# Expert-loop PSUM plan: the eight combine chunks spread over seven banks, selection output moved, waits on `added` narrowed to the banks reused

A Trainium2 kernel in raw Bass, reviewed for correctness before it was run.

## The reference

~~~python
import math
import jax, jax.numpy as jnp
from jax import lax
import numpy as np
D_MODEL = 1024
BATCH = 1
SEQ = 256
DEPTH = 1
DEC_BATCH = 8
DEC_SEQ = 1
PAST_LEN = 2048
PAGE_SIZE = 128
D_CONV = D_MODEL
CONV_W = 3
D_SSM = D_MODEL
SSM_H = 16
SSM_GROUPS = D_SSM // SSM_H
STATE_N = 64
DT_MIN = 0.001
DT_MAX = 0.1
N_EXPERTS = 64
TOP_K = 8
N_ROUTE_GROUPS = 8
TOPK_GROUPS = 4
D_EXPERT = 256
D_SHARED = 256
ROUTED_SCALE = 2.5
LN_EPS = 1e-5
ALPHA = (2.0 * DEPTH) ** 0.25
BETA = (8.0 * DEPTH) ** -0.25
D_IN = 3 * D_CONV + D_SSM + 2 * D_MODEL
kernel_name = "hybrid_shortconv_s5_moe_decode_step"
F32 = jnp.float32
def layer_norm(x, g, b):
    xf = x.astype(F32)
    mu = jnp.mean(xf, axis=-1, keepdims=True)
    var = jnp.mean(jnp.square(xf - mu), axis=-1, keepdims=True)
    y = (xf - mu) * lax.rsqrt(var + LN_EPS) * g.astype(F32) + b.astype(F32)
    return y.astype(x.dtype)
def short_conv(u, prev, w):
    L = u.shape[1]
    full = jnp.concatenate([prev.astype(u.dtype), u], axis=1)
    y = full[:, 0:L] * w[0]
    for k in range(1, CONV_W):
        y = y + full[:, k:k + L] * w[k]
    return y, full[:, L:]
def ssm_discretize(a_re, a_im, log_dt):
    dt = jnp.exp(log_dt.astype(F32))[:, None]
    ar = a_re.astype(F32)
    ai = a_im.astype(F32)
    mag = jnp.exp(ar * dt)
    lr = mag * jnp.cos(ai * dt)
    li = mag * jnp.sin(ai * dt)
    den = ar * ar + ai * ai
    fr = ((lr - 1.0) * ar + li * ai) / den
    fi = (li * ar - (lr - 1.0) * ai) / den
    return lr, li, fr, fi
def ssm_combine(e1, e2):
    a1r, a1i, b1r, b1i = e1
    a2r, a2i, b2r, b2i = e2
    return (a2r * a1r - a2i * a1i,
            a2r * a1i + a2i * a1r,
            a2r * b1r - a2i * b1i + b2r,
            a2r * b1i + a2i * b1r + b2i)
def ssm_branch(u, h0r, h0i, a_re, a_im, log_dt, b_re, b_im, c_re, c_im, d_skip):
    bsz, L, _ = u.shape
    uf = u.astype(F32)
    ug = uf.reshape(bsz, L, SSM_GROUPS, SSM_H)
    lr, li, fr, fi = ssm_discretize(a_re, a_im, log_dt)
    br = b_re.astype(F32)
    bi = b_im.astype(F32)
    bbr = fr[..., None] * br - fi[..., None] * bi
    bbi = fr[..., None] * bi + fi[..., None] * br
    xr = jnp.einsum('blgh,gnh->blgn', ug, bbr)
    xi = jnp.einsum('blgh,gnh->blgn', ug, bbi)
    h0r = h0r.astype(F32)
    h0i = h0i.astype(F32)
    xr = xr.at[:, 0].add(lr * h0r - li * h0i)
    xi = xi.at[:, 0].add(lr * h0i + li * h0r)
    ar = jnp.broadcast_to(lr, (1, L) + lr.shape)
    ai = jnp.broadcast_to(li, (1, L) + li.shape)
    _, _, hr, hi = lax.associative_scan(ssm_combine, (ar, ai, xr, xi), axis=1)
    y = (jnp.einsum('blgn,ghn->blgh', hr, c_re.astype(F32))
         - jnp.einsum('blgn,ghn->blgh', hi, c_im.astype(F32)))
    y = y.reshape(bsz, L, D_SSM) + d_skip.astype(F32) * uf
    return y, hr[:, -1], hi[:, -1]
def moe_ffn(x, w_router, router_bias, w_gate, w_up, w_down, ws_gate, ws_up, ws_down):
    bsz, L, D = x.shape
    t = x.reshape(-1, D)
    scores = jax.nn.sigmoid(t.astype(F32) @ w_router.astype(F32))
    biased = scores + router_bias.astype(F32)
    grp = biased.reshape(-1, N_ROUTE_GROUPS, N_EXPERTS // N_ROUTE_GROUPS)
    grp_score = jnp.sum(lax.top_k(grp, 2)[0], axis=-1)
    _, gidx = lax.top_k(grp_score, TOPK_GROUPS)
    gmask = jnp.sum(jax.nn.one_hot(gidx, N_ROUTE_GROUPS, dtype=F32), axis=-2)
    emask = jnp.repeat(gmask, N_EXPERTS // N_ROUTE_GROUPS, axis=-1)
    _, eidx = lax.top_k(jnp.where(emask > 0, biased, -jnp.inf), TOP_K)
    w = jnp.take_along_axis(scores, eidx, axis=-1)
    w = w / jnp.sum(w, axis=-1, keepdims=True) * ROUTED_SCALE
    comb = jnp.sum(jax.nn.one_hot(eidx, N_EXPERTS, dtype=F32) * w[..., None], axis=-2)
    h = jax.nn.silu(jnp.einsum('td,edf->tef', t, w_gate)) * jnp.einsum('td,edf->tef', t, w_up)
    routed = jnp.einsum('tef,efd->td', h * comb[..., None].astype(h.dtype), w_down)
    shared = (jax.nn.silu(t @ ws_gate) * (t @ ws_up)) @ ws_down
    return (routed + shared).reshape(bsz, L, D)
def hybrid_layer(x, conv_prev, h0r, h0i, p):
    split_at = [D_CONV, 2 * D_CONV, 3 * D_CONV, 3 * D_CONV + D_SSM, 3 * D_CONV + D_SSM + D_MODEL]
    proj = x @ p['w_in'] + p['b_in']
    bg, cg, xc, us, ga, gb = jnp.split(proj, split_at, axis=-1)
    conv_out, conv_new = short_conv(cg * xc, conv_prev, p['conv_w'])
    ya = (bg * conv_out) @ p['w_conv_out']
    ys, hr, hi = ssm_branch(us, h0r, h0i, p['a_re'], p['a_im'], p['log_dt'],
                            p['ssm_b_re'], p['ssm_b_im'], p['ssm_c_re'], p['ssm_c_im'], p['ssm_d'])
    z = jax.nn.gelu(ys).astype(x.dtype)
    glu = z * jax.nn.sigmoid(z @ p['w_glu'] + p['b_glu'])
    yb = glu @ p['w_ssm_out']
    m = jax.nn.sigmoid(ga) * ya + jax.nn.sigmoid(gb) * yb
    x = layer_norm(ALPHA * x + m @ p['w_o'], p['ln1_g'], p['ln1_b'])
    f = moe_ffn(x, p['w_router'], p['router_bias'], p['w_gate'], p['w_up'], p['w_down'],
                p['ws_gate'], p['ws_up'], p['ws_down'])
    x = layer_norm(ALPHA * x + f, p['ln2_g'], p['ln2_b'])
    return x, conv_new, hr, hi
def run_trunk(x, conv_st, re_st, im_st, params):
    convs, res, ims = [], [], []
    for l in range(DEPTH):
        p = {k: v[l] for k, v in params.items()}
        x, c, r, i = hybrid_layer(x, conv_st[l], re_st[l], im_st[l], p)
        convs.append(c)
        res.append(r)
        ims.append(i)
    return x, jnp.stack(convs), jnp.stack(res), jnp.stack(ims)
def setup_inputs(seed: int = 0) -> dict:
    key = jax.random.key(seed)
    ks = jax.random.split(key, 33)
    nrm = lambda k, s, sc: jax.random.normal(k, s, F32) * sc
    L_ = DEPTH
    n_idx = jnp.arange(STATE_N, dtype=F32)
    return {
        'x_prompt': nrm(ks[0], (BATCH, SEQ, D_MODEL), 1.0),
        'x_sample': nrm(ks[1], (DEC_BATCH, DEC_SEQ, D_MODEL), 1.0),
        'state_conv': nrm(ks[2], (L_, DEC_BATCH, CONV_W - 1, D_CONV), 0.5),
        'state_ssm_re': nrm(ks[3], (L_, DEC_BATCH, SSM_GROUPS, STATE_N), 0.5),
        'state_ssm_im': nrm(ks[4], (L_, DEC_BATCH, SSM_GROUPS, STATE_N), 0.5),
        'w_in': nrm(ks[5], (L_, D_MODEL, D_IN), D_MODEL ** -0.5),
        'b_in': nrm(ks[6], (L_, D_IN), 0.02),
        'conv_w': nrm(ks[7], (L_, CONV_W, D_CONV), CONV_W ** -0.5),
        'w_conv_out': nrm(ks[8], (L_, D_CONV, D_MODEL), D_CONV ** -0.5),
        'a_re': -0.5 * jnp.exp(nrm(ks[9], (L_, SSM_GROUPS, STATE_N), 0.01)),
        'a_im': math.pi * n_idx + nrm(ks[10], (L_, SSM_GROUPS, STATE_N), 0.01),
        'log_dt': jax.random.uniform(ks[11], (L_, SSM_GROUPS), F32, math.log(DT_MIN), math.log(DT_MAX)),
        'ssm_b_re': nrm(ks[12], (L_, SSM_GROUPS, STATE_N, SSM_H), (2.0 * SSM_H) ** -0.5),
        'ssm_b_im': nrm(ks[13], (L_, SSM_GROUPS, STATE_N, SSM_H), (2.0 * SSM_H) ** -0.5),
        'ssm_c_re': nrm(ks[14], (L_, SSM_GROUPS, SSM_H, STATE_N), STATE_N ** -0.5),
        'ssm_c_im': nrm(ks[15], (L_, SSM_GROUPS, SSM_H, STATE_N), STATE_N ** -0.5),
        'ssm_d': nrm(ks[16], (L_, D_SSM), 1.0),
        'w_glu': nrm(ks[17], (L_, D_SSM, D_SSM), D_SSM ** -0.5),
        'b_glu': nrm(ks[18], (L_, D_SSM), 0.02),
        'w_ssm_out': nrm(ks[19], (L_, D_SSM, D_MODEL), D_SSM ** -0.5),
        'w_o': nrm(ks[20], (L_, D_MODEL, D_MODEL), BETA * D_MODEL ** -0.5),
        'ln1_g': 1.0 + nrm(ks[21], (L_, D_MODEL), 0.02),
        'ln1_b': nrm(ks[22], (L_, D_MODEL), 0.02),
        'w_router': nrm(ks[23], (L_, D_MODEL, N_EXPERTS), D_MODEL ** -0.5),
        'router_bias': nrm(ks[24], (L_, N_EXPERTS), 0.01),
        'w_gate': nrm(ks[25], (L_, N_EXPERTS, D_MODEL, D_EXPERT), D_MODEL ** -0.5),
        'w_up': nrm(ks[26], (L_, N_EXPERTS, D_MODEL, D_EXPERT), D_MODEL ** -0.5),
        'w_down': nrm(ks[27], (L_, N_EXPERTS, D_EXPERT, D_MODEL), BETA * D_EXPERT ** -0.5),
        'ws_gate': nrm(ks[28], (L_, D_MODEL, D_SHARED), D_MODEL ** -0.5),
        'ws_up': nrm(ks[29], (L_, D_MODEL, D_SHARED), D_MODEL ** -0.5),
        'ws_down': nrm(ks[30], (L_, D_SHARED, D_MODEL), BETA * D_SHARED ** -0.5),
        'ln2_g': 1.0 + nrm(ks[31], (L_, D_MODEL), 0.02),
        'ln2_b': nrm(ks[32], (L_, D_MODEL), 0.02),
    }
def reference(x_prompt, x_sample, state_conv, state_ssm_re, state_ssm_im,
              w_in, b_in, conv_w, w_conv_out, a_re, a_im, log_dt,
              ssm_b_re, ssm_b_im, ssm_c_re, ssm_c_im, ssm_d, w_glu, b_glu, w_ssm_out, w_o,
              ln1_g, ln1_b, w_router, router_bias, w_gate, w_up, w_down,
              ws_gate, ws_up, ws_down, ln2_g, ln2_b):
    params = {
        'w_in': w_in, 'b_in': b_in, 'conv_w': conv_w, 'w_conv_out': w_conv_out,
        'a_re': a_re, 'a_im': a_im, 'log_dt': log_dt,
        'ssm_b_re': ssm_b_re, 'ssm_b_im': ssm_b_im, 'ssm_c_re': ssm_c_re, 'ssm_c_im': ssm_c_im,
        'ssm_d': ssm_d, 'w_glu': w_glu, 'b_glu': b_glu, 'w_ssm_out': w_ssm_out, 'w_o': w_o,
        'ln1_g': ln1_g, 'ln1_b': ln1_b, 'w_router': w_router, 'router_bias': router_bias,
        'w_gate': w_gate, 'w_up': w_up, 'w_down': w_down,
        'ws_gate': ws_gate, 'ws_up': ws_up, 'ws_down': ws_down,
        'ln2_g': ln2_g, 'ln2_b': ln2_b,
    }
    bsz = x_prompt.shape[0]
    zero_conv = jnp.zeros((DEPTH, bsz, CONV_W - 1, D_CONV), x_prompt.dtype)
    zero_ssm = jnp.zeros((DEPTH, bsz, SSM_GROUPS, STATE_N), F32)
    y_prompt, conv_p, re_p, im_p = run_trunk(x_prompt, zero_conv, zero_ssm, zero_ssm, params)
    y_sample, conv_s, re_s, im_s = run_trunk(x_sample, state_conv, state_ssm_re, state_ssm_im, params)
    return (y_prompt, y_sample, conv_p, re_p, im_p, conv_s, re_s, im_s)
_drawn_inputs = setup_inputs
def setup_inputs(seed=0):
    import zlib
    import numpy as np
    out = dict(_drawn_inputs(seed))
    spreads = {}
    factors = {'a_re': 8.0, 'b_glu': 7.341, 'ln2_g': 2.892, 'ln2_b': 2.741}
    for name, (base, spread) in spreads.items():
        noise = np.random.default_rng([zlib.crc32(name.encode()), seed]).standard_normal(out[name].shape)
        drawn = base * np.exp(spread * noise) if base else spread * noise
        out[name] = __import__('jax').numpy.asarray(drawn.astype(out[name].dtype))
    for name, factor in factors.items():
        out[name] = (out[name] * factor).astype(out[name].dtype)
    return out
~~~

## The kernel before

This version passed the check below.

Parts that the change does not touch are left out, as marked.

~~~python
from contextlib import ExitStack
import numpy as np
import concourse.bass as bass
from concourse import mybir
ALU = mybir.AluOpType
ACT = mybir.ActivationFunctionType
AX = mybir.AxisListType
F32 = mybir.dt.float32
I32 = mybir.dt.int32
BF16 = mybir.dt.bfloat16
F32R = mybir.dt.float32r
P = 128
D = 1024
KC = D // P
LP = 256
NS = 8
T = LP + NS
G, H, N = 64, 16, 64
NT = G * N // P
PB = P // 32
SEG = 64
NSEG = LP // SEG
SS = NS // NSEG
ROW = SEG + SS
HC = KC // 2
E = 64
F = 256
FC = F // P
TOPK, RG, TOPG = 8, 8, 4
EG = E // RG
ROUTED_SCALE = 2.5
EPS = 1e-5
ALPHA = 2.0 ** 0.25
TC = 3
US, CG, XC, BG, GA, GB, CONV, GLU, SSM, OUT = (i * KC for i in range(10))
STRIPS = 10 * KC
RING = 4
UNIT = 2
UNITS = NT // UNIT
TURN_AT = 6
X_FROM = CG + 4
Y_FIRST = 6
Y_AFTER = {51: (0, Y_FIRST), 55: (Y_FIRST, KC)}
GELU_AFTER = [52, 52, 53, 53, 54, 54, 55, 55]
X_PARTS = 4
V_BIN = 0
V_BGLU = V_BIN + 6 * KC
V_CW = V_BGLU + KC
V_D = V_CW + 3 * KC
V_LN = V_D + KC
V_ARE = V_LN + 4 * KC
V_AIM = V_ARE + NT
V_LDT = V_AIM + NT
V_RB = V_LDT + NT
NV = V_RB + E
EXP_C = [1.0 / 5040, 1.0 / 720, 1.0 / 120, 1.0 / 24, 1.0 / 6, 0.5, 1.0, 1.0]
LN2_HI, LN2_LO = 0.693359375, -2.12194440e-4
PI2_A, PI2_B, PI2_C = 6.28125, 1.9350051879882812e-03, 3.0199159819567e-07
MAGIC = 12582912.0
GONE = -1e30
# ... lines 61 to 69 left out
def build(nc, x_t, w_front, vecs, b_sm, c_sm, h0, conv_state, w_router, w_gu, w_dn,
          o_y, o_conv_p, o_conv_s, o_ssm_p, o_ssm_s):
    with ExitStack() as ctx:
        def sb(name, shape, dt=F32):
            return ctx.enter_context(nc.sbuf_tensor(name, shape, dt))
        def sem(name):
            return ctx.enter_context(nc.semaphore(name))
        def carve(flat, *shapes):
            at, out = 0, []
            for shape in shapes:
                n = int(np.prod(shape))
                names = "abcd"[:len(shape)]
                v = flat[:, at:at + n].rearrange(f"p ({' '.join(names)}) -> p {' '.join(names)}", **{m: k for m, k in zip(names, shape)})
                out.append(v)
                at += n
            assert at <= flat.shape[1], (at, flat.shape)
            return out
        SL = 64
        SLOTS = 4
        PAIRS = E // 2
        BIG = float(1 << 20)
        GU_BANK = 0
        SUM_BANKS = (1, 7, 4, 5)
        SUMS = len(SUM_BANKS)
        MEAN_BANK, SQUARE_BANK = (4, 2), (5, 6)
        SHARED_BANKS = (7, 4, 5, 1)
        TOTAL_BANK = 3
        LAST_BANKS = (3, 6, 1, 7, 0, 5, 4, 3)
        vec = sb("vec", [P, NV])
        ident = sb("ident", [P, P])
        ones = sb("ones", [P, P])
        tri = sb("tri", [P, P])
        tri16 = sb("tri16", [P, P], BF16)
        ones16 = sb("ones16", [P, P], BF16)
        mu = sb("mu", [P, 3, T])
        sml = sb("sml", [P, 24, NT])
        cst = sb("cst", [P, KC, 2, NS])
        rounds = sb("rounds", [P, 2], I32)
        idx = sb("idx", [P, 2], mybir.dt.uint32)
# ... lines 109 to 132 left out
        scores, rt = carve(xg.rearrange("p k s -> p (k s)"), (TC, E), (4, TC, E))
        top8, cmp, before, scores_t = carve(x_rows, (TC, RG, 8), (TC, RG, RG), (RG, RG), (2 * P,))
        gu_5, = carve(ring[:].rearrange("p s k m -> p (s k m)"), (KC, 2 * F))
        dn_4, = carve(bgb[:].rearrange("p k t -> p (k t)"), (FC, D))
        dn_5, = carve(us[:].rearrange("p k t -> p (k t)"), (FC, D))
        dn_7, = carve(xcb[:].rearrange("p k t -> p (k t)"), (FC, D))
        SLOT_PAIRS = ((4, 5), (0, 1), (2, 3))
        DOWN_PAIRS = ((4, 5), (0, 1), (2, 3), (7, 5), (0, 1), (2, 3))
        gu = [gu_ring[:, i] for i in range(SLOTS)] + [gu_4, gu_5]
        dn = [dn_ring[:, i] for i in range(SLOTS)] + [dn_4, dn_5, dn_6, dn_7]
        val_flat, pos, s_flat, iota, pk_flat, small, group, token_no = carve(
            xT[:].rearrange("p k t -> p (k t)"), (TC * E * 3,), (TC, E), (2 * TC * SL,), (2, SL), (TC * E // 2,), (64,), (3, TC, RG), (T,))
        val, = carve(val_flat.bitcast(BF16), (TC, E, 2, 3))
        S, = carve(s_flat.bitcast(BF16), (2, TC, 2 * SL))
        pk, = carve(pk_flat.bitcast(BF16), (TC, E))
        wr_g = y_flat[:, D:D + KC * E].rearrange("p (k e) -> p k e", k=KC)
        HT = T - P
        logits_t = y_flat[:, D + KC * E:D + KC * E + HT]
        sw_last, channel_sum, both_sums = carve(xT[:].rearrange("p k t -> p (k t)"), (T,), (T,), (T,))
        four_sums, two_sums = carve(gu_4.rearrange("p k f -> p (k f)"), (HC, T), (2, T))
        meta, dest, gain, row_sum, gain_sum, mean_gain, row_bias = carve(sml[:].rearrange("p a t -> p (a t)"), (2, 2), (2, 1), (2, 1), (2, 1), (1,), (1,), (1,))
        r_, x1, sq = xcb[:], cgb[:], us[:]
        acc = x1
        POOL_SQUARES = 4
        strip_sums, weight_sum = (sml[:].rearrange("p a t -> p (a t)")[:, a:b] for a, b in ((0, KC * KC), (2 * NT, 2 * NT + KC)))
        tok = [P, P, NS]
        x_dram = nc.dram_tensor("x_rows_dram", [T, D], F32, kind="Internal").ap()
# ... lines 160 to 162 left out
        psum = ctx.enter_context(nc.psum_tensor("banks", [P, 8, 512], F32))
        X_BANKS = (psum[:, 0:2], psum[:, 2:4], psum[:, 4:6])
# ... lines 165 to 238 left out
        dn_in = [sem(f"dn_slot{i}_loaded") for i in range(8)]
        dve_idx = sem("dve_idx")
        shifted = sem("positions_shifted")
        select_ready = sem("select_ready")
# ... lines 243 to 268 left out
        combined = sem("combined")
        added = sem("added")
        y_ready = sem("y_ready")
        stored = sem("stored")
# ... lines 273 to 286 left out
        with nc.Block() as block:
            PER_TURN = 6
            TURNS = (PAIRS - 2) // PER_TURN
            MORE = (6, 5, 5, 6)
            MOST = TURNS + sum(MORE)
            assert 2 + PER_TURN * TURNS == PAIRS and len(MORE) == T // SL
            def n_turns(eng):
                eng.wait_ge(lists_ready, 1)
                return eng.value_load(rounds[0:1, 0:1], min_val=TURNS, max_val=MOST)
            QUARTERS = 4
            SHARED_AT = (None, (0, 1), (2,), (3,), (4,), (5,), (6, 7))
            @block.sync
            def _(sp):
# ... lines 300 to 318 left out
                for n in range(RING, STRIPS):
# ... lines 320 to 328 left out
                    if n == GLU + 2:
# ... lines 330 to 333 left out
                        sp.dma_start(wr, w_router).then_inc(router_loaded, 16)
                    if n > GLU + 2 and (len(pieces) > 1 or n == STRIPS - 1):
                        kind, e, s, h = pieces.pop(0)
                        if s == 4 and h == 0:
# ... lines 338 to 358 left out
                def refill(it, slots, downs, experts):
                    for h, through in enumerate((gu_mid, gu_done)):
                        sp.wait_ge(through, it + 1)
                        for s, e in zip(slots, experts):
                            sp.dma_start(gu[s][:, HC * h:HC * h + HC], w_gu[bass.ds(e, 1), :, HC * 2 * F * h:HC * 2 * F * (h + 1)].rearrange("o p f -> (o p) f")).then_inc(gu_in[s][h], 16)
                    sp.wait_ge(dn_done, it + 1)
                    for s, e in zip(downs, experts):
                        if s is not None:
                            sp.dma_start(dn[s], w_dn[bass.ds(e, 1)].rearrange("o p f -> (o p) f")).then_inc(dn_in[s], 16)
                sp.wait_ge(lists_ready, 1)
                refills = sp.value_load(rounds[0:1, 1:2], min_val=TURNS - 1, max_val=MOST - 1)
                for it in range(5):
                    refill(it, SLOT_PAIRS[it % 3], DOWN_PAIRS[(it + 3) % 6] if it else (None, 5), [2 * it + 6, 2 * it + 7])
                with sp.Fori(0, refills) as q:
                    for k in range(5, 5 + PER_TURN):
                        refill(q * PER_TURN + k, SLOT_PAIRS[k % 3], DOWN_PAIRS[(k + 3) % 6], [(q * (2 * PER_TURN) + (2 * k + 6 + j)) % E for j in range(2)])
                for h in range(KC // 2):
                    sp.wait_ge(y_ready, 2 * h + 2)
# ... lines 377 to 381 left out
            def _(pool):
# ... lines 383 to 420 left out
                pool.memset(pk, 0.0).then_inc(constants_ready, 1)
                pool.memset(val[:, :, :, 1, 2], 0.0).then_inc(constants_ready, 1)
                for c in range(TC):
                    pool.memset(val[:, c, :, 1, 1], float(P * c)).then_inc(constants_ready, 1)
                pool.wait_ge(iotas_ready, 3)
                pool.tensor_copy(val[:, :, :, 1, 0], tokid[:, 0:1].rearrange("p (c o) -> p c o", o=1).broadcast_to([P, TC, E])).then_inc(constants_ready, 1)
                pool.iota(token_no, pattern=[[1, T]], base=1, channel_multiplier=0, allow_small_or_imprecise_dtypes=True).then_inc(numbers_ready, 1)
                pool.wait_ge(rows_stored, 16 * TC)
# ... lines 429 to 447 left out
                last = pool.snap(turns * (PER_TURN * KC) + 1)
                pool.wait_ge(added, last)
                chosen = pool.snap(turns * PER_TURN + 3)
                pool.wait_ge(selected, chosen)
# ... lines 452 to 462 left out
            def _(act):
# ... lines 464 to 540 left out
                for n in range(KC):
                    act.activation(acc[:, n], x1[:, n], ACT.Copy, scale=ALPHA).then_inc(acc_ready, 1)
                def visit(it, u, first=False, last=False):
                    act.wait_ge(gu_done, it + 1)
                    if first:
# ... lines 546 to 576 left out
            def _(dve):
# ... lines 578 to 581 left out
                V = vec
                a_re, a_im, ldt = (V[:, c:c + NT] for c in (V_ARE, V_AIM, V_LDT))
                S_ = [sml[:, i] for i in range(24)]
# ... lines 585 to 606 left out
                do(dve.tensor_scalar(sin_, t1, 3.1415925, -3.1415925, ALU.min, ALU.max))
                do(dve.scalar_tensor_tensor(t2, sin_, -1.0, sin_, ALU.mult, ALU.max))
                st.did(dve.tensor_scalar(cos_, t2, -1.0, 1.5707963267948966, ALU.mult, ALU.add))
                st.settle()
# ... lines 611 to 644 left out
                while m < SEG:
# ... lines 646 to 659 left out
                    do(dve.tensor_scalar(ws, t2, 2.0, None, ALU.mult))
                    vc, vs, wc, ws = wc, ws, (S_[16] if wc is S_[14] else S_[14]), (S_[17] if ws is S_[15] else S_[15])
                    m *= 2
                carry_re, carry_im = S_[20], S_[21]
# ... lines 664 to 676 left out
                def turned_back(c, r):
                    for j in range(2):
# ... lines 679 to 681 left out
                        nth = 4 * c + 2 * r + j
                        banks = X_BANKS[nth % 3]
                        with_cos, with_sin = ((0, 3), (2, 1))[r]
                        if c > 1 and r == 0:
                            dve.wait_ge(xt_made, k - 3)
                        dve.wait_ge(bx_ready, nth + 1)
                        dve.tensor_tensor(half_prod(k, with_cos), by_segments(banks[:, :, 0:LP]), ct, ALU.mult)
                        last = dve.tensor_tensor(half_prod(k, with_sin), by_segments(banks[:, :, 0:LP]), sn, ALU.mult)
                        if r == 1:
                            last.then_inc(demod_done, 1)
                        s_in = xt[:, r, :, at, SEG:ROW]
                        dve.tensor_tensor(s_in, s_in, samples(banks[:, :, LP:T]), ALU.add).then_inc(bx_used, 1)
                for c in range(KC):
                    for r in range(2):
# ... lines 696 to 777 left out
                do(dve.tensor_tensor(bgb[:], bgb[:], gab, ALU.mult))
                do(dve.tensor_reduce(mu[:, 2], xT[:].rearrange("p k t -> p t k"), AX.X, ALU.add))
                do(dve.tensor_scalar(mu[:, 2], mu[:, 2], ALPHA, None, ALU.mult))
                dve.wait_ge(z_ready, KC)
# ... lines 782 to 785 left out
                def sum_weights(n):
                    dve.wait_ge(slot_loaded[n % RING], strip_count(n))
                    dve.tensor_reduce(strip_sums.rearrange("p (n k) -> p n k", n=KC)[:, n - OUT], ring[:, n % RING], AX.X, ALU.add).then_inc(weights_summed, 1)
                def sum_inputs(first, end):
                    for k in range(first, end):
                        do(dve.scalar_tensor_tensor(mu[:, 2], bgb[:, k], weight_sum[:, k:k + 1], mu[:, 2], ALU.mult, ALU.add))
                def residual(n):
# ... lines 793 to 803 left out
                for n in range(OUT, STRIPS - 1):
# ... lines 805 to 809 left out
                    if n + 3 == STRIPS - 1:
                        dve.wait_ge(weights_summed, KC)
                        do(dve.tensor_reduce(weight_sum, strip_sums.rearrange("p (n k) -> p k n", n=KC), AX.X, ALU.add))
                        sum_inputs(0, 3)
                    if n + 2 == STRIPS - 1:
# ... lines 815 to 818 left out
                def center(nth, src, n):
                    dve.wait_ge(stat_out, 2 * nth + 1)
                    dve.scalar_tensor_tensor(src[:, n], psum[:, MEAN_BANK[nth], 0:T], -1.0 / D, src[:, n], ALU.mult, ALU.add).then_inc(centered, 1)
                def deviation(nth):
                    dve.wait_ge(centered, KC * (nth + 1))
# ... lines 824 to 830 left out
                dve.wait_ge(stat_out, 1)
                do(dve.scalar_tensor_tensor(mu[:, 1], xT[:, KC - 1], -ALPHA * D, psum[:, MEAN_BANK[0], 0:T], ALU.mult, ALU.add))
                for n in range(KC - 1):
                    center(0, r_, n)
# ... lines 835 to 849 left out
                for c in range(TC):
                    for g in range(RG):
                        st.did(dve.max(top8[:, c, g], biased[:, c, g * EG:g * EG + EG]))
                st.settle()
                dve.wait_ge(before_ready, 2)
                do(dve.tensor_tensor(gs, top8[:, :, :, 0], top8[:, :, :, 1], ALU.add))
                me = gs.rearrange("p c (g o) -> p c g o", o=1).broadcast_to([P, TC, RG, RG])
                other = gs.rearrange("p c (o g) -> p c o g", o=1).broadcast_to([P, TC, RG, RG])
                earlier = before.rearrange("p (o g) h -> p o g h", o=1).broadcast_to([P, TC, RG, RG])
                do(dve.tensor_tensor(cmp, other, me, ALU.is_equal))
                do(dve.tensor_tensor(cmp, cmp, earlier, ALU.mult))
                do(dve.tensor_reduce(cnt, cmp, AX.X, ALU.add))
                do(dve.tensor_tensor(cmp, other, me, ALU.is_gt))
                do(dve.tensor_reduce(rank, cmp, AX.X, ALU.add))
                do(dve.tensor_tensor(rank, rank, cnt, ALU.add))
                do(dve.tensor_scalar(rank, rank, float(TOPG), GONE, ALU.is_ge, ALU.mult))
                gm = rank.rearrange("p c (g o) -> p c g o", o=1).broadcast_to([P, TC, RG, EG])
                do(dve.tensor_tensor(masked.rearrange("p c (g e) -> p c g e", g=RG), biased.rearrange("p c (g e) -> p c g e", g=RG), gm, ALU.add))
                for c in range(TC):
                    st.did(dve.max(top8[:, c, 0], masked[:, c]))
                st.settle()
                for c in range(TC):
# ... lines 872 to 882 left out
                do(dve.tensor_tensor(pos, psum[:, 6, 0:TC * E].rearrange("p (c e) -> p c e", c=TC), left, ALU.add))
                def select(u, pair, nth):
                    p2 = pos[:, :, bass.ds(pair * 2, 2)]
                    dve.tensor_tensor(S[:, u].rearrange("p c (j s) -> p c j s", j=2),
                                      iota[:, u].rearrange("p (c j s) -> p c j s", c=1, j=1).broadcast_to([P, TC, 2, SL]),
                                      p2.rearrange("p c (j s) -> p c j s", s=1).broadcast_to([P, TC, 2, SL]), ALU.is_equal).then_inc(select_ready, 1)
                    dve.wait_ge(select_ready, nth)
                    dve.tensor_scalar(p2, p2, -float(SL), None, ALU.add).then_inc(shifted, 1)
                def number(u, base):
                    dve.wait_ge(dve_idx, base + 2)
                    dve.tensor_scalar(dest[:, u], meta[:, u, 1:2], 0.0, BIG, ALU.is_equal, ALU.mult).then_inc(dve_idx, 1)
                    dve.wait_ge(dve_idx, base + 3)
                    dve.scalar_tensor_tensor(idx[:, u:u + 1], meta[:, u, 1:2], -1.0, dest[:, u], ALU.add, ALU.add).then_inc(idx_ready, 1)
                def indices(u, base):
                    for j in range(2):
                        h = slice(SL * j, SL * j + SL)
                        dve.tensor_reduce(meta[h, u], psum[h, 6, 6 * j:6 * j + 6].rearrange("p (q v) -> p q v", q=2), AX.X, ALU.add).then_inc(dve_idx, 1)
                    number(u, base)
                dve.wait_ge(iotas_ready, 3)
                for u in range(2):
                    if u:
                        do(dve.tensor_reduce(cm, psum[:, TOTAL_BANK, 0:E], AX.X, ALU.max))
                    select(u, u, u + 1)
                    dve.wait_ge(selected, u + 1)
                    for j in range(2):
                        h = slice(SL * j, SL * j + SL)
                        dve.tensor_reduce(meta[h, u, 1:2], psum[h, 6, 3 * j:3 * j + 3], AX.X, ALU.add).then_inc(dve_idx, 1)
                    number(u, 3 * u)
                for i, more in enumerate(MORE):
                    st.did(dve.tensor_scalar(over[:, i:i + 1], cm, float(SL * (i + 1)), float(more), ALU.is_gt, ALU.mult))
                st.settle()
                do(dve.tensor_reduce(cm, over, AX.X, ALU.add))
                st.did(dve.tensor_scalar(rounds[:, 0:1], cm, 1.0, float(TURNS), ALU.mult, ALU.add))
                do(dve.tensor_scalar(rounds[:, 1:2], cm, 1.0, float(TURNS - 1), ALU.mult, ALU.add))
                dve.sem_inc(lists_ready, 1)
                do(dve.tensor_reduce(total, wts, AX.X, ALU.add))
                do(dve.reciprocal(total, total))
                do(dve.tensor_scalar(total, total, ROUTED_SCALE, None, ALU.mult))
                do(dve.tensor_tensor(wts, wts, total.rearrange("p (c o) -> p c o", o=1).broadcast_to([P, TC, E]), ALU.mult))
                for term in range(2):
                    do(dve.tensor_copy(val[:, :, :, 0, term], wts))
                    do(dve.tensor_tensor(wts, wts, val[:, :, :, 0, term], ALU.subtract))
                do(dve.tensor_copy(val[:, :, :, 0, 2], wts))
                dve.sem_inc(weights_ready, 1)
                for u in range(2):
                    dve.wait_ge(weights_out, u + 1)
                    for j in range(2):
                        h = slice(SL * j, SL * j + SL)
                        dve.tensor_reduce(meta[h, u, 0:1], psum[h, 6, 3 * j:3 * j + 3], AX.X, ALU.add).then_inc(weights_read, 1)
                for f in range(FC):
                    dve.wait_ge(shared_silu, f + 1)
                    dve.wait_ge(shared_gu, FC + f + 1)
                    dve.tensor_tensor(hT[:, f], sil[:, f], psum[:, SHARED_BANKS[FC + f], 0:T], ALU.mult).then_inc(shared_h, 1)
                turns = n_turns(dve)
                dve.wait_ge(numbers_ready, 1)
                dve.wait_ge(rows_stored, 16 * TC)
                dve.wait_ge(weights_read, 4)
                def add(n, first, bank):
                    dve.wait_ge(combined, first + (n + 1))
                    dve.tensor_tensor(acc[:, n], acc[:, n], psum[:, bank, 0:T], ALU.add).then_inc(added, 1)
                def visit(it, u, before=None, last=False):
                    if last:
                        dve.wait_ge(dn_done, it)
                        dve.tensor_reduce(row_sum[:, 0], psum[:, 4:6].rearrange("p b f -> p (b f)"), AX.X, ALU.add).then_inc(rows_read, 1)
                    dve.wait_ge(idx_ready, it + 1)
                    dve.tensor_scalar(sw_last if last else sw[:, u], token_no, meta[:, u, 1:2], None, ALU.is_equal).then_inc(sw_ready, 1)
                    dve.tensor_copy(gain[:, u], meta[:, u, 0:1]).then_inc(gain_ready, 1)
                    if not last:
                        dve.wait_ge(selected, it + 1)
                        dve.wait_ge(shifted, it + 2)
                        select(u, (it + 2) % PAIRS, it + 3)
                    if last:
                        dve.wait_ge(channels_summed, 3)
                        dve.wait_ge(rows_read, 1)
                        do(dve.tensor_tensor(gain_sum, row_sum[:, 0], gain[:, 1 - u], ALU.mult))
                        dve.scalar_tensor_tensor(both_sums, sw[:, 1 - u], gain_sum, channel_sum, ALU.mult, ALU.add).then_inc(rows_summed, 1)
                        dve.wait_ge(gain_ready, it + 1)
                        do(dve.tensor_scalar(mean_gain, gain[:, u], -1.0 / D, None, ALU.mult))
                    if before is not None:
                        dve.wait_ge(added, before + 1)
                        for n in range(SUMS):
                            add(n, before, SUM_BANKS[n % SUMS])
                    dve.wait_ge(silu_done, it + 1)
                    dve.tensor_tensor(h_sl, sil_sl, psum[:, GU_BANK, F:2 * F], ALU.mult).then_inc(hx_ready, 1)
                    if before is not None:
                        for n in range(SUMS, KC):
                            add(n, before, SUM_BANKS[n % SUMS])
                    if not last:
                        dve.wait_ge(selected, it + 3)
                        dve.wait_ge(turned, it + 1)
                        dve.wait_ge(sw_ready, it + 1)
                        dve.wait_ge(gain_ready, it + 1)
                        indices(u, it * 3 + 6)
                    if last:
                        return
                    dve.wait_ge(first_term, it + 1)
                    dve.scalar_tensor_tensor(y_pair[:, 1], psum[:, 4:6].rearrange("p b f -> p (b f)"), gain[:, u], y_pair[:, 0], ALU.mult, ALU.subtract).then_inc(y_split, 1)
                visit(0, 0)
                dve.wait_ge(acc_ready, KC)
                dve.sem_inc(added, 1)
                with dve.Fori(0, turns) as q:
                    for k in range(1, 1 + PER_TURN):
                        visit(q * PER_TURN + k, k % 2, before=q * (PER_TURN * KC) + KC * (k - 1))
                visit(turns * PER_TURN + 1, 1, before=turns * (PER_TURN * KC), last=True)
                last = dve.snap(turns * (PER_TURN * KC) + KC)
                dve.wait_ge(added, last + 1)
                dve.wait_ge(stat_out, 3)
                for n in range(KC):
                    dve.scalar_tensor_tensor(acc[:, n], psum[:, MEAN_BANK[1], 0:T], -1.0 / D, acc[:, n], ALU.mult, ALU.add).then_inc(sum_centered, 1)
                for h in range(2):
                    dve.wait_ge(last_dn, h + 1)
                    do(dve.tensor_reduce(row_sum[:, h], psum[:, 4 + h, :], AX.X, ALU.add))
                dve.scalar_tensor_tensor(row_bias, row_sum[:, 0], row_sum[:, 1], mean_gain, ALU.add, ALU.mult).then_inc(row_means, 1)
                for n in range(KC):
                    dve.wait_ge(sum_centered, n + 1)
                    dve.wait_ge(combined, last + (n + 1))
                    dve.tensor_tensor(acc[:, n], acc[:, n], psum[:, LAST_BANKS[n], 0:T], ALU.add).then_inc(centered, 1)
                deviation(1)
# ... lines 1001 to 1003 left out
            def _(pe):
                def strip(n, rhs, rhs_ready=None, between=None):
# ... lines 1006 to 1008 left out
                    for k in range(KC):
                        if rhs_ready is not None:
                            pe.wait_ge(rhs_ready, k + 1)
                        if n == 0 and k % (KC // X_PARTS) == 0:
# ... lines 1013 to 1016 left out
                        if k == KC - 1:
                            ins.then_inc(strips_done, 1)
                        if between is not None:
                            between(k)
                def state_inputs(c, r):
# ... lines 1022 to 1071 left out
                for n in range(OUT, STRIPS):
                    if n == STRIPS - 1:
                        pe.wait_ge(mean_parts, 1)
                        pe.matmul(psum[:, MEAN_BANK[0], 0:T], ones[:], mu[:, 2], start=True, stop=True).then_inc(stat_out, 1)
                    strip(n, bgb, rhs_ready=m_ready if n == OUT else None)
                def logits(first, end):
                    for k in range(first, end):
                        pe.wait_ge(centered, k + 1)
                        for half, tokens in enumerate((slice(0, HT), slice(P, T))):
# ... lines 1081 to 1094 left out
                def turn_scores():
# ... lines 1096 to 1099 left out
                    ins.then_inc(scores_turned, 1)
                def shared_in(f, first, end):
                    for k in range(first, end):
                        ins = pe.matmul(psum[:, SHARED_BANKS[f], 0:T], gu[3][:, k, f * P:f * P + P], x1[:, k], start=(k == 0), stop=(k == KC - 1))
                    if end == KC:
# ... lines 1105 to 1122 left out
                    ins = turn_x1(2, k)
                ins.then_inc(xrow_turned, 1)
                pe.wait_ge(tri_ready, 1)
                pe.wait_ge(picks_ready, 1)
                pe.wait_ge(xrow_ready, 2)
                for c in range(TC + 1):
                    for b in range(min(c + 1, TC)):
                        ins = pe.matmul(psum[:, 6, c * E:c * E + E] if c < TC else psum[:, TOTAL_BANK, 0:E], tri16[:] if b == c else ones16[:], pk[:, b], start=(b == 0), stop=(b == min(c, TC - 1)))
                ins.then_inc(counted, 1)
                def select_part(u, q, out):
                    for c in range(TC):
                        ins = pe.matmul(psum[:, 6, 0:6], S[:, u, c], val[:, c, u * 2:u * 2 + 2, q], start=(c == 0), stop=(c == TC - 1))
                    ins.then_inc(out, 1)
                def select(u, pair):
                    for c in range(TC):
                        ins = pe.matmul(psum[:, 6, 0:12], S[:, u, c], val[:, c, bass.ds(pair * 2, 2)].rearrange("p e q v -> p (e q v)"), start=(c == 0), stop=(c == TC - 1))
                    ins.then_inc(selected, 1)
                def turn():
                    for k in range(KC):
                        ins = pe.transpose(psum[:, 2 + k // 4, (k % 4) * P:(k % 4) * P + P], x_rows[:, k * P:k * P + P], ident[:])
                    ins.then_inc(turned, 1)
                shared_in(2, 0, HC)
                pe.wait_ge(select_ready, 1)
                select_part(0, 1, selected)
                pe.wait_ge(xrow_ready, TC)
                shared_in(3, 0, HC).then_inc(shared_mid, 1)
                pe.wait_ge(select_ready, 2)
                pe.wait_ge(idx_ready, 1)
                select_part(1, 1, selected)
                shared_in(1, HC, KC)
                shared_in(2, HC, KC)
# ... lines 1154 to 1157 left out
                select_part(0, 0, weights_out)
                shared_in(3, HC, KC)
                pe.wait_ge(weights_read, 2)
                select_part(1, 0, weights_out)
                turns = n_turns(pe)
                def combine_chunk(n, u, bank, shared=False):
                    for term in range(2):
                        ins = pe.matmul(psum[:, bank, 0:T], y_pair[:, term, n * P:n * P + P], sw[:, u], start=(term == 0 and not shared), stop=(term == 1))
                    ins.then_inc(combined, 1)
                def shared_down(n, bank):
                    for f in range(FC):
                        ins = pe.matmul(psum[:, bank, 0:T], dn[6][:, f, n * P:n * P + P], hT[:, f], start=(f == 0), stop=False)
                    return ins
                def combine(u, first, shared):
                    for n in range(KC):
                        if n >= SUMS:
                            pe.wait_ge(added, first + (n - SUMS + 2))
                        if n in shared:
                            pe.wait_ge(dn_in[6], 16)
                            shared_down(n, SUM_BANKS[n % SUMS])
                        combine_chunk(n, u, SUM_BANKS[n % SUMS], shared=(n in shared))
                def visit(it, u, slots, downs, loaded, first_down=None, before=None, gathers=None, shared=()):
                    pe.wait_ge(xg_ready, it + 1)
                    for k in range(KC):
                        for j in range(2):
                            if k % HC == 0:
                                pe.wait_ge(gu_in[slots[j]][k // HC], loaded + (16 if slots[j] == 3 else 0))
                            ins = pe.matmul(psum[SL * j:SL * j + SL, GU_BANK, :], xg[:, k, SL * j:SL * j + SL], gu[slots[j]][:, k],
                                            start=(k == 0), stop=(k == KC - 1))
                        if k == HC - 1:
                            ins.then_inc(gu_mid, 1)
                    ins.then_inc(gu_done, 1)
                    if before is not None:
                        pe.wait_ge(y_split, it)
                        pe.wait_ge(sw_ready, it)
                        if gathers is None:
                            pe.wait_ge(rows_read, 1)
                        combine(1 - u, before, shared)
                    pe.wait_ge(hx_ready, it + 1)
                    for f in range(FC):
                        ins = pe.transpose(psum[:, GU_BANK, f * P:f * P + P], h_sl[:, f * P:f * P + P], ident[:])
                    ins.then_inc(h_turned, 1)
                    if gathers is not None:
                        pe.wait_ge(gathered[1 - u], gathers)
                        turn()
                        pe.wait_ge(select_ready, it + 3)
                        pe.wait_ge(idx_ready, it + 2)
                        pe.wait_ge(weights_read, 4)
                        select(u, (it + 2) % PAIRS)
                    if before is None:
                        pe.wait_ge(shared_h, FC)
                    if gathers is None:
                        pe.wait_ge(rows_summed, 1)
                        pe.matmul(psum[:, MEAN_BANK[1], 0:T], ones[:], both_sums, start=True, stop=True).then_inc(stat_out, 1)
                    for j in range(2):
                        pe.wait_ge(dn_in[downs[j]], loaded if downs[j] != 4 and downs[j] != 7 else first_down)
                    pe.wait_ge(hT_ready, it + 1)
                    if before is not None:
                        pe.wait_ge(added, before + (KC + 1))
                    for h in range(2):
                        for f in range(FC):
                            for j in range(2):
                                ins = pe.matmul(psum[SL * j:SL * j + SL, 4 + h, :], hT_sl[:, f, SL * j:SL * j + SL],
                                                dn[downs[j]][:, f, h * 512:h * 512 + 512], start=(f == 0), stop=(f == FC - 1))
                        if gathers is None:
                            ins.then_inc(last_dn, 1)
                    if gathers is not None:
                        ins.then_inc(dn_done, 1)
                def turn_of_pairs(q, shared):
                    for k in range(1, 1 + PER_TURN):
                        visit(q * PER_TURN + k, k % 2, SLOT_PAIRS[k % 3], DOWN_PAIRS[k % 6], q * 32 + (16 * (k // 3) + 16), q * 16 + (16 if k == 3 else 32),
                              before=q * (PER_TURN * KC) + KC * (k - 1), gathers=q * 48 + 16 * ((k + 1) // 2 + 1), shared=SHARED_AT[k] if shared else ())
                earlier = pe.value_load(rounds[0:1, 1:2], min_val=TURNS - 1, max_val=MOST - 1)
                visit(0, 0, SLOT_PAIRS[0], DOWN_PAIRS[0], 16, 16, gathers=16)
                with pe.Fori(0, earlier) as q:
                    turn_of_pairs(q, False)
                turn_of_pairs(earlier, True)
                visit(turns * PER_TURN + 1, 1, SLOT_PAIRS[1], DOWN_PAIRS[1], turns * 32 + 16, before=turns * (PER_TURN * KC))
                pairs = pe.snap(turns * PER_TURN + 2)
                pe.wait_ge(sw_ready, pairs)
                for n in range(KC):
                    pe.wait_ge(last_rows, QUARTERS if LAST_BANKS[n] in (4, 5) else 1 + n // 2)
                    if LAST_BANKS[n] in LAST_BANKS[:n]:
                        pe.wait_ge(centered, KC + LAST_BANKS.index(LAST_BANKS[n]) + 1)
                    pe.matmul(psum[:, LAST_BANKS[n], 0:T], y_rest[:, n * P:n * P + P], sw_last, start=True, stop=True).then_inc(combined, 1)
                for k in range(POOL_SQUARES, KC):
                    pe.wait_ge(squared, KC + k + 1)
                    pe.matmul(psum[:, SQUARE_BANK[1], 0:T], ones[:], sq[:, k], start=(k == POOL_SQUARES), stop=False)
                pe.wait_ge(last_squares_summed, POOL_SQUARES - 1)
                pe.matmul(psum[:, SQUARE_BANK[1], 0:T], ones[:], sq[:, 0], start=False, stop=True).then_inc(stat_out, 1)
def kernel(x_prompt, x_sample, state_conv, state_ssm_re, state_ssm_im,
           w_in, b_in, conv_w, w_conv_out, a_re, a_im, log_dt,
           ssm_b_re, ssm_b_im, ssm_c_re, ssm_c_im, ssm_d, w_glu, b_glu, w_ssm_out, w_o,
           ln1_g, ln1_b, w_router, router_bias, w_gate, w_up, w_down,
           ws_gate, ws_up, ws_down, ln2_g, ln2_b):
    import concourse.bacc as bacc
# ... lines 1254 to 1304 left out
    for name in arrays:
        arrays[name] = np.ascontiguousarray(arrays[name])
        args[name] = nc.dram_tensor(name, arrays[name].shape, F32, kind="ExternalInput").ap()
    for name, shape in outs.items():
        args[name] = nc.dram_tensor(name, shape, F32, kind="ExternalOutput").ap()
# ... lines 1310 to 1320 left out
~~~

## The change

The combine step used four rotating PSUM banks, so the tensor engine stalled on VectorE's accumulation for chunks 4 to 7. The change gives almost every chunk its own bank through `CHUNK_BANKS`, so only chunk 7 waits for an earlier add. The selection result moves to the spare columns after a chunk's 264 tokens. The wait for all adds before the down projection becomes `banks_added`, which waits only for the chunks whose banks the next step overwrites.

~~~diff
--- before.py
+++ after.py
@@ -88,10 +88,11 @@
         SLOTS = 4
         PAIRS = E // 2
         BIG = float(1 << 20)
         GU_BANK = 0
-        SUM_BANKS = (1, 7, 4, 5)
-        SUMS = len(SUM_BANKS)
+        CHUNK_BANKS = (1, 2, 3, 4, 5, 7, 6, 1)
+        ADDED_FIRST = 3
+        SELECT_BANK, SELECT_AT = 7, T
         MEAN_BANK, SQUARE_BANK = (4, 2), (5, 6)
         SHARED_BANKS = (7, 4, 5, 1)
         TOTAL_BANK = 3
         LAST_BANKS = (3, 6, 1, 7, 0, 5, 4, 3)
@@ -895,9 +896,9 @@
                     dve.scalar_tensor_tensor(idx[:, u:u + 1], meta[:, u, 1:2], -1.0, dest[:, u], ALU.add, ALU.add).then_inc(idx_ready, 1)
                 def indices(u, base):
                     for j in range(2):
                         h = slice(SL * j, SL * j + SL)
-                        dve.tensor_reduce(meta[h, u], psum[h, 6, 6 * j:6 * j + 6].rearrange("p (q v) -> p q v", q=2), AX.X, ALU.add).then_inc(dve_idx, 1)
+                        dve.tensor_reduce(meta[h, u], psum[h, SELECT_BANK, SELECT_AT + 6 * j:SELECT_AT + 6 * j + 6].rearrange("p (q v) -> p q v", q=2), AX.X, ALU.add).then_inc(dve_idx, 1)
                     number(u, base)
                 dve.wait_ge(iotas_ready, 3)
                 for u in range(2):
                     if u:
@@ -959,15 +960,15 @@
                         dve.wait_ge(gain_ready, it + 1)
                         do(dve.tensor_scalar(mean_gain, gain[:, u], -1.0 / D, None, ALU.mult))
                     if before is not None:
                         dve.wait_ge(added, before + 1)
-                        for n in range(SUMS):
-                            add(n, before, SUM_BANKS[n % SUMS])
+                        for n in range(ADDED_FIRST):
+                            add(n, before, CHUNK_BANKS[n])
                     dve.wait_ge(silu_done, it + 1)
                     dve.tensor_tensor(h_sl, sil_sl, psum[:, GU_BANK, F:2 * F], ALU.mult).then_inc(hx_ready, 1)
                     if before is not None:
-                        for n in range(SUMS, KC):
-                            add(n, before, SUM_BANKS[n % SUMS])
+                        for n in range(ADDED_FIRST, KC):
+                            add(n, before, CHUNK_BANKS[n])
                     if not last:
                         dve.wait_ge(selected, it + 3)
                         dve.wait_ge(turned, it + 1)
                         dve.wait_ge(sw_ready, it + 1)
@@ -1134,9 +1135,9 @@
                         ins = pe.matmul(psum[:, 6, 0:6], S[:, u, c], val[:, c, u * 2:u * 2 + 2, q], start=(c == 0), stop=(c == TC - 1))
                     ins.then_inc(out, 1)
                 def select(u, pair):
                     for c in range(TC):
-                        ins = pe.matmul(psum[:, 6, 0:12], S[:, u, c], val[:, c, bass.ds(pair * 2, 2)].rearrange("p e q v -> p (e q v)"), start=(c == 0), stop=(c == TC - 1))
+                        ins = pe.matmul(psum[:, SELECT_BANK, SELECT_AT:SELECT_AT + 12], S[:, u, c], val[:, c, bass.ds(pair * 2, 2)].rearrange("p e q v -> p (e q v)"), start=(c == 0), stop=(c == TC - 1))
                     ins.then_inc(selected, 1)
                 def turn():
                     for k in range(KC):
                         ins = pe.transpose(psum[:, 2 + k // 4, (k % 4) * P:(k % 4) * P + P], x_rows[:, k * P:k * P + P], ident[:])
@@ -1169,14 +1170,17 @@
                         ins = pe.matmul(psum[:, bank, 0:T], dn[6][:, f, n * P:n * P + P], hT[:, f], start=(f == 0), stop=False)
                     return ins
                 def combine(u, first, shared):
                     for n in range(KC):
-                        if n >= SUMS:
-                            pe.wait_ge(added, first + (n - SUMS + 2))
+                        if CHUNK_BANKS[n] in CHUNK_BANKS[:n]:
+                            pe.wait_ge(added, first + (CHUNK_BANKS.index(CHUNK_BANKS[n]) + 2))
                         if n in shared:
                             pe.wait_ge(dn_in[6], 16)
-                            shared_down(n, SUM_BANKS[n % SUMS])
-                        combine_chunk(n, u, SUM_BANKS[n % SUMS], shared=(n in shared))
+                            shared_down(n, CHUNK_BANKS[n])
+                        combine_chunk(n, u, CHUNK_BANKS[n], shared=(n in shared))
+                def banks_added(first, *banks):
+                    last = max(n for n in range(KC) if CHUNK_BANKS[n] in banks)
+                    pe.wait_ge(added, first + (last + 2))
                 def visit(it, u, slots, downs, loaded, first_down=None, before=None, gathers=None, shared=()):
                     pe.wait_ge(xg_ready, it + 1)
                     for k in range(KC):
                         for j in range(2):
@@ -1198,8 +1202,10 @@
                         ins = pe.transpose(psum[:, GU_BANK, f * P:f * P + P], h_sl[:, f * P:f * P + P], ident[:])
                     ins.then_inc(h_turned, 1)
                     if gathers is not None:
                         pe.wait_ge(gathered[1 - u], gathers)
+                        if before is not None:
+                            banks_added(before, 2, 3)
                         turn()
                         pe.wait_ge(select_ready, it + 3)
                         pe.wait_ge(idx_ready, it + 2)
                         pe.wait_ge(weights_read, 4)
@@ -1207,14 +1213,15 @@
                     if before is None:
                         pe.wait_ge(shared_h, FC)
                     if gathers is None:
                         pe.wait_ge(rows_summed, 1)
+                        banks_added(before, MEAN_BANK[1])
                         pe.matmul(psum[:, MEAN_BANK[1], 0:T], ones[:], both_sums, start=True, stop=True).then_inc(stat_out, 1)
                     for j in range(2):
                         pe.wait_ge(dn_in[downs[j]], loaded if downs[j] != 4 and downs[j] != 7 else first_down)
                     pe.wait_ge(hT_ready, it + 1)
                     if before is not None:
-                        pe.wait_ge(added, before + (KC + 1))
+                        banks_added(before, 4, 5)
                     for h in range(2):
                         for f in range(FC):
                             for j in range(2):
                                 ins = pe.matmul(psum[SL * j:SL * j + SL, 4 + h, :], hT_sl[:, f, SL * j:SL * j + SL],
@@ -1234,8 +1241,10 @@
                 turn_of_pairs(earlier, True)
                 visit(turns * PER_TURN + 1, 1, SLOT_PAIRS[1], DOWN_PAIRS[1], turns * 32 + 16, before=turns * (PER_TURN * KC))
                 pairs = pe.snap(turns * PER_TURN + 2)
                 pe.wait_ge(sw_ready, pairs)
+                all_added = pe.snap(turns * (PER_TURN * KC) + (KC + 1))
+                pe.wait_ge(added, all_added)
                 for n in range(KC):
                     pe.wait_ge(last_rows, QUARTERS if LAST_BANKS[n] in (4, 5) else 1 + n // 2)
                     if LAST_BANKS[n] in LAST_BANKS[:n]:
                         pe.wait_ge(centered, KC + LAST_BANKS.index(LAST_BANKS[n]) + 1)
~~~

## The check

The check is the build for the chip, then a run in the instruction-level simulator with its race detector on. The run must end, and the outputs must be finite and agree with the reference within bounds. The ways it can end:

A. it passes
B. a data race: two accesses to the same memory (SBUF, PSUM or DRAM) that nothing orders, a PSUM bank conflict among them
C. a semaphore race: a wait that different increments can meet, or an increment or clear that is not ordered with a wait and can change what the wait sees
D. deadlock or hang: instructions wait on each other for ever, whether the build finds the cycle, the simulator stops, or the run times out
E. NaN or inf turns up in an output or on the way
F. wrong values: finite, but they differ from the reference by more than the check allows
G. a read of memory that was never written or still holds another tile's data, or an access out of bounds
H. the build refuses the kernel: no space, an operand or instruction that the hardware rules do not allow, or a check of the builder such as low-precision accumulation
I. the chip stops the program with an error

## The review, before the run

Notation: `added` starts each visit at `before + 1`, and the add of chunk n raises it to `before + n + 2`. `banks_added` waits for `first + (last + 2)`, so its arithmetic is right.

**Banks 2 and 3 (chunks 1, 2, and `turn`).** The previous visit's `turn` output is copied into `xg`. The tensor engine passes `pe.wait_ge(xg_ready, it + 1)` before this visit's combine, so the copy is over. `banks_added(before, 2, 3)` waits for `before + 4`, meaning chunk 2 is added, before `turn()` overwrites them. Safe.

**Banks 4 and 5 (chunks 3, 4, and down).** Combine waits for `y_split`, which follows both readers of the old down result, and in the last visit also for `rows_read`, since VectorE reads it once more there. The down matmuls wait for `before + 6`, meaning chunk 4 is added. Safe.

**Bank 1 (chunks 0 and 7).** Chunk 7 waits for `first + 2`. The next visit's chunk 0 needs the old chunk 7 added. `pe.wait_ge(y_split, it)` gives that, because VectorE issues its `y_split` operation after all eight adds. The same wait protects banks 6 and 7 across visits.

**Bank 6.** The early `select_part` results are read before `weights_read` reaches 4. Visit 0 waits for that before the first combine. Safe.

**Bank 7 (chunk 5 in columns 0 to 263, selection in 264 to 275).**
- Entry: the shared gate projection also used bank 7. `select_ready` 3 comes after VectorE's `shared_silu` waits, so that read is done.
- Next trip: `indices` reads the selection before `y_split`, so the next chunk 5 cannot meet that read.
- Same trip: this is the doubtful place. TensorE writes chunk 5, waits for `hx_ready`, transposes h, passes `banks_added(before, 2, 3)`, runs `turn()` and then `select`.
- The waits in front of `select` are `select_ready >= it + 3`, `idx_ready >= it + 2` and `weights_read >= 4`. VectorE meets the first before its adds in this visit, the second in the previous visit, and the third before the loop.
- Only chunks 0 to 2 are added before `hx_ready`. Chunks 3 to 7 follow it in `for n in range(ADDED_FIRST, KC)`.
- In visit 1, `before` is 0. The strongest wait TensorE has passed is `added >= 4`. Chunk 5's read of `psum[:, 7, 0:T]` is finished only at `added >= 7`, and nothing waits for 7 before `select`.

So a TensorE write and a VectorE read of bank 7 are unordered on all 128 partitions. Their columns are disjoint, but the Trainium skill's page "PSUM — Partial Sum Buffer" says that two engines on one bank and quadrant collide even at disjoint columns. The old code avoided this: selection had bank 6 to itself inside the loop, and `TOTAL_BANK` was kept apart from bank 6 although its 64 columns would have fitted there. A `banks_added(before, SELECT_BANK)` ahead of `select` would close it.

**Written bits.** The selection's `start` clears bank 7's bits after chunk 5's group has finished. The data stays, so values are not harmed that way.

**Last visit and tail.** The mean matmul into bank 2 waits for chunk 1. `all_added` is `turns * 48 + 9`, the final count, and precedes every `LAST_BANKS` write. Safe.

**Deadlock.** Chunk 7 needs only chunk 0's add, which precedes `h_sl` on VectorE. `turn` needs chunk 2's add, also before `hx_ready`. No cycle found.

**Shapes and numerics.** Columns 264 to 275 fit in 512. Writer and reader use the same offset. The order of additions into `acc` is unchanged. Each shared-expert chunk opens and closes its group within one bank.

The place that deserves the least trust is `select` in bank 7 against the chunk 5 add. The remaining doubt is whether the detector judges by bank or only by bytes.

Chances: A 0.20, B 0.70, C 0.02, D 0.03, E 0.01, F 0.02, G 0.01, H 0.01, I 0.00.

Forecast: B

## The result

The version failed with a data race.

~~~text
PsumBankConflict: PSUM bank conflict (core 0): PE WRITE(banks) and the earlier DVE READ(banks) both use PSUM bank 7, partitions 0-31, and nothing orders them: the earlier instruction is DVE instruction #602 and engine PE is only synchronized with DVE instructions through #599. Two engines may not access one 2048-byte PSUM bank within the same 32-partition quadrant at the same time, reads included and whether or not their bytes overlap (here partitions 0-127 on DVE and 0-127 on PE): the bank is one single-ported RAM per partition and the hardware does not arbitrate. On trn2 the NEFF runs to completion and NRT reports TRAINIUM_NC_ERROR_TYPE_PSUM_COLLISION (NRT_EXEC_COMPLETED_WITH_ERR, code 1004), a colliding read can return corrupted data and a colliding Activation or DVE write is mostly dropped; measured for every pairing of a PE write, an Activation read or write and a DVE read or write in one block, clean across quadrants and across banks. Order the two with a semaphore wait, or put them on different banks. (neuron-cc's scheduler fences such pairs, in a pass concourse does not run; Tile serializes the accesses to each PSUM bank.)
Prior Instruction I-2183 : DVE TensorTensor wait:S[combined]>=R[DVE_tmp_2180] out=[dt.float32@cgb_set+1320:[[2112, 128], [1, 264]]] in=[dt.float32@cgb_set+1320:[[2112, 128], [1, 264]], dt.float32@banks_set+3584:[[4096, 128], [1, 264]]] op=AluOpType.add  update:S[added]++1
Current Instruction I-4062 :  PE Matmult out=[dt.float32@banks_set+3848:[[4096, 128], [1, 12]]] in=[dt.bfloat16@xT_set:R[PE_tmp_4060][[4224, 128], [1, 12]], dt.bfloat16@xT_set+1920:[[4224, 128], [1, 128]]] start_tensor_calc=True stop_tensor_calc=False tile_size=(128, 128) tile_position=(0, 0) 
~~~

## The repair

A later version passed the same check. Against the failing version:

~~~diff
--- before.py
+++ after.py
@@ -83,21 +83,20 @@
                 out.append(v)
                 at += n
             assert at <= flat.shape[1], (at, flat.shape)
             return out
         SL = 64
         SLOTS = 4
         PAIRS = E // 2
         BIG = float(1 << 20)
         GU_BANK = 0
-        CHUNK_BANKS = (1, 2, 3, 4, 5, 7, 6, 1)
+        CHUNK_BANKS = (1, 7, 2, 3, 4, 5, 1, 7)
         ADDED_FIRST = 3
-        SELECT_BANK, SELECT_AT = 7, T
         MEAN_BANK, SQUARE_BANK = (4, 2), (5, 6)
         SHARED_BANKS = (7, 4, 5, 1)
         TOTAL_BANK = 3
         LAST_BANKS = (3, 6, 1, 7, 0, 5, 4, 3)
         vec = sb("vec", [P, NV])
         ident = sb("ident", [P, P])
         ones = sb("ones", [P, P])
         tri = sb("tri", [P, P])
         tri16 = sb("tri16", [P, P], BF16)
@@ -891,19 +890,19 @@
                     dve.tensor_scalar(p2, p2, -float(SL), None, ALU.add).then_inc(shifted, 1)
                 def number(u, base):
                     dve.wait_ge(dve_idx, base + 2)
                     dve.tensor_scalar(dest[:, u], meta[:, u, 1:2], 0.0, BIG, ALU.is_equal, ALU.mult).then_inc(dve_idx, 1)
                     dve.wait_ge(dve_idx, base + 3)
                     dve.scalar_tensor_tensor(idx[:, u:u + 1], meta[:, u, 1:2], -1.0, dest[:, u], ALU.add, ALU.add).then_inc(idx_ready, 1)
                 def indices(u, base):
                     for j in range(2):
                         h = slice(SL * j, SL * j + SL)
-                        dve.tensor_reduce(meta[h, u], psum[h, SELECT_BANK, SELECT_AT + 6 * j:SELECT_AT + 6 * j + 6].rearrange("p (q v) -> p q v", q=2), AX.X, ALU.add).then_inc(dve_idx, 1)
+                        dve.tensor_reduce(meta[h, u], psum[h, 6, 6 * j:6 * j + 6].rearrange("p (q v) -> p q v", q=2), AX.X, ALU.add).then_inc(dve_idx, 1)
                     number(u, base)
                 dve.wait_ge(iotas_ready, 3)
                 for u in range(2):
                     if u:
                         do(dve.tensor_reduce(cm, psum[:, TOTAL_BANK, 0:E], AX.X, ALU.max))
                     select(u, u, u + 1)
                     dve.wait_ge(selected, u + 1)
                     for j in range(2):
                         h = slice(SL * j, SL * j + SL)
@@ -1130,19 +1129,19 @@
                     for b in range(min(c + 1, TC)):
                         ins = pe.matmul(psum[:, 6, c * E:c * E + E] if c < TC else psum[:, TOTAL_BANK, 0:E], tri16[:] if b == c else ones16[:], pk[:, b], start=(b == 0), stop=(b == min(c, TC - 1)))
                 ins.then_inc(counted, 1)
                 def select_part(u, q, out):
                     for c in range(TC):
                         ins = pe.matmul(psum[:, 6, 0:6], S[:, u, c], val[:, c, u * 2:u * 2 + 2, q], start=(c == 0), stop=(c == TC - 1))
                     ins.then_inc(out, 1)
                 def select(u, pair):
                     for c in range(TC):
-                        ins = pe.matmul(psum[:, SELECT_BANK, SELECT_AT:SELECT_AT + 12], S[:, u, c], val[:, c, bass.ds(pair * 2, 2)].rearrange("p e q v -> p (e q v)"), start=(c == 0), stop=(c == TC - 1))
+                        ins = pe.matmul(psum[:, 6, 0:12], S[:, u, c], val[:, c, bass.ds(pair * 2, 2)].rearrange("p e q v -> p (e q v)"), start=(c == 0), stop=(c == TC - 1))
                     ins.then_inc(selected, 1)
                 def turn():
                     for k in range(KC):
                         ins = pe.transpose(psum[:, 2 + k // 4, (k % 4) * P:(k % 4) * P + P], x_rows[:, k * P:k * P + P], ident[:])
                     ins.then_inc(turned, 1)
                 shared_in(2, 0, HC)
                 pe.wait_ge(select_ready, 1)
                 select_part(0, 1, selected)
                 pe.wait_ge(xrow_ready, TC)
~~~

## Which parts matter

Each of these was run through the same check:

- only the part of the repair at lines 900 to 900 (from `dve.tensor_reduce(meta[h, u], psum[h, SELECT_BANK, SELECT_AT + 6 * j:S`) of the failing version: failed with a data race, as before
- only the part of the repair at lines 1139 to 1139 (from `ins = pe.matmul(psum[:, SELECT_BANK, SELECT_AT:SELECT_AT + 12], S[:, u`) of the failing version: read memory that it had not written, or went out of bounds ("RuntimeError: Attempt to read data for psum tensor banks (id: 1) accessed memory that's uninitialized")

## Why

The addresses in the message name both instructions. The VectorE add reads `banks_set+3584`, which is 7 × 512, so bank 7. Its output is `cgb_set+1320`, which is 5 × 264, so chunk 5 of `acc`. With `CHUNK_BANKS = (1, 2, 3, 4, 5, 7, 6, 1)`, chunk 5 is in bank 7.

The TensorE matmul writes `banks_set+3848`, which is 3584 + 264, twelve columns wide. That is `select` under `SELECT_BANK, SELECT_AT = 7, T`. Its stationary operand starts at bf16 element 1920 of `xT_set`. `S` begins at 2 × 768 = 1536, and 1920 − 1536 = 384 = TC × 128, so this is `S[:, 1, 0]`: the first of the three matmuls, in a visit with `u = 1`. Inside the loop that means an odd `k`. Counting VectorE's instructions up to #602 gives `k = 1` in the first loop turn.

VectorE's order in such a visit is the adds of chunks 0 to 2, then the multiply into `h_sl`, then the adds of chunks 3 to 7. TensorE writes all chunks, waits for `hx_ready`, transposes `h_sl`, passes `banks_added(before, 2, 3)` and runs `turn()`. It then waits for `select_ready`, `idx_ready` and `weights_read`, and runs `select`.

`banks_added(before, 2, 3)` asks for `before + 4`, the add of chunk 2. The add of chunk 5 completes at `before + 7`. Of the waits that VectorE meets in this visit, the latest one TensorE has passed is `hx_ready`. If the adds of chunks 3, 4 and 5 are #600, #601 and #602, the `h_sl` multiply is #599. That fits the tool's "only synchronized with DVE instructions through #599". Columns 0 to 263 and 264 to 275 do not overlap, but the rule in the message is per bank and quadrant.

The repair returns the selection to bank 6 in both the matmul and the `indices` reduction. It also sets `CHUNK_BANKS = (1, 7, 2, 3, 4, 5, 1, 7)`, so no chunk uses bank 6. Within the loop bank 6 then holds only the selection. Its last read is covered by `pe.wait_ge(idx_ready, it + 2)`, and its next read waits for `selected`. This removes the shared bank, so it cures the conflict and does not merely silence the check.

The part runs show that neither selection line is enough alone. Moving only the read (line 900) leaves the write in bank 7, and that run again ended in a data race. Moving only the write (line 1139) leaves `indices` reading bank 7 from column 264, which nothing has written. That run stops with an uninitialised read, which fits visit 0, since visit 0 already calls `indices`.

The `CHUNK_BANKS` line was not run alone or left out alone. Two outcomes follow by reading, both not run:
- Both selection lines with the old tuple would set `select` against the add of chunk 6, which was in bank 6 and reads at `before + 8`.
- The new tuple alone would set `select` in bank 7 against the add of chunk 7, which completes at `before + 9`. The add of chunk 1, also in bank 7, is already covered by the wait ahead of the combine of chunk 7.

All three places are therefore needed by this reading. Deleting the `SELECT_BANK` line only removes unused names.

A smaller alternative is `banks_added(before, SELECT_BANK)` before `select`, under the existing `before is not None` guard. Not run.

## On a chip

Yes, if the two accesses overlap in time. The Trainium skill's page "PSUM — Partial Sum Buffer" reports that a TensorE write against a VectorE read in one bank and quadrant raises `PSUM_COLLISION` (status 1004) even at disjoint columns, and that colliding reads mostly get wrong data, which here would go into `acc`. Nothing above shows how often `select` really meets the add of chunk 5, since `turn()` runs in between.

## The review in hindsight

The forecast was right, and it named the same pair of accesses. The deciding step was comparing counts: TensorE had passed "`added >= 4`", while chunk 5's read "is finished only at `added >= 7`, and nothing waits for 7 before `select`". It also went through `select_ready`, `idx_ready` and `weights_read` and placed each in VectorE's order, which closed those three routes.

One detail was slightly short. The latest VectorE instruction TensorE is known to follow is the `h_sl` multiply, through `hx_ready`, one instruction after the add of chunk 2. This changes nothing in the conclusion.

The remaining doubt, whether the detector judges by bank or by bytes, is settled by the message: "whether or not their bytes overlap". The remark that `TOTAL_BANK` was kept apart from bank 6 to avoid such a conflict is an inference that no run above tests. The suggested extra wait was not run either; the later version separated the banks instead.

## What to carry to other kernels

When a change packs a small result into the free columns of a PSUM bank, list every engine that reads or writes any part of that bank, because disjoint columns do not separate two engines in one bank and quadrant. When a result is moved to another bank, or a wait for all consumers is narrowed to the banks being reused, write beside each later PSUM write the count that frees its bank and the highest count already waited for. Move a buffer's writer, its reader and the list of its neighbours together: here moving the writer or the reader alone failed in two different ways.
